# A change to a kernel

A Trainium2 kernel in Tile. Each change is traced through the code before it is run; then its result is given, and at the end why.

## The inputs

From the reference program:

~~~python
D_MODEL = 1024
BATCH = 1
SEQ = 1024
DEPTH = 1
DEC_BATCH = 1
DEC_SEQ = 1024
PAST_LEN = 128
HEAD_DIM = 64
N_HEADS_A = D_MODEL // (2 * HEAD_DIM)
N_HEADS_B = D_MODEL // (2 * HEAD_DIM)
N_KV_B = N_HEADS_B // 4
WIDTH_A = N_HEADS_A * HEAD_DIM
WIDTH_B = N_HEADS_B * HEAD_DIM
MIX_WIDTH = WIDTH_A + WIDTH_B
KV_WIDTH_B = N_KV_B * HEAD_DIM
IN_COLS = 3 * WIDTH_A + WIDTH_B + 2 * KV_WIDTH_B
IN_SPLITS = (WIDTH_A, 2 * WIDTH_A, 3 * WIDTH_A, 3 * WIDTH_A + WIDTH_B, 3 * WIDTH_A + WIDTH_B + KV_WIDTH_B)
DILATED_PATTERNS = ((128, 1), (512, 4), (2048, 16))
N_MEM = 256
N_HEADS_MEM = 4
HEAD_DIM_MEM = D_MODEL // N_HEADS_MEM
D_FF = 2816
CONV_W = 3
GRID_W = 64
ROPE_THETA = 10000.0
Q_BLOCK = 128
LN_EPS = 1e-5
RMS_EPS = 1e-6
kernel_name = 'hybrid_dilated_axial_gqa_encoder'
_first_inputs = setup_inputs
_narrow_inputs = setup_inputs
~~~

The reference program's inputs, by name, type and shape:

~~~text
x_prompt: float32 [1, 1024, 1024]
x_sample: float32 [1, 1024, 1024]
mem_prompt: float32 [1, 256, 1024]
mem_sample: float32 [1, 256, 1024]
w_in: float32 [1, 1024, 2304]
q_norm_g: float32 [1, 64]
k_norm_g: float32 [1, 64]
out_norm_a: float32 [1, 512]
out_norm_b: float32 [1, 512]
w_o: float32 [1, 1024, 1024]
ln1_g: float32 [1, 1024]
ln1_b: float32 [1, 1024]
wc_q: float32 [1, 1024, 1024]
wc_k: float32 [1, 1024, 1024]
wc_v: float32 [1, 1024, 1024]
wc_o: float32 [1, 1024, 1024]
ln2_g: float32 [1, 1024]
ln2_b: float32 [1, 1024]
w_up: float32 [1, 1024, 5632]
conv_w: float32 [1, 3, 2816]
conv_b: float32 [1, 2816]
w_down: float32 [1, 2816, 1024]
ln3_g: float32 [1, 1024]
ln3_b: float32 [1, 1024]
~~~

## The kernel

This version passes the check below. Parts that the changes do not touch are left out, as marked.

~~~python
import itertools
import math
from contextlib import ExitStack
import numpy as np
import concourse.bass as bass
import concourse.tile as tile
from concourse import mybir
F32 = mybir.dt.float32
F32R = mybir.dt.float32r
AF = mybir.ActivationFunctionType
ALU = mybir.AluOpType
X = mybir.AxisListType.X
D = 1024
T = 1024
NT = 8
NMEM = 256
DFF = 2816
NFF = DFF // 128
ALPHA = 2.0 ** 0.25
LN_EPS = 1e-5
RMS_EPS = 1e-6
BIG = 1.0e30
def _angles(pos, dim):
    inv = np.float32(10000.0) ** (-np.arange(0, dim, 2, dtype=np.float32) / np.float32(dim))
    ang = pos.astype(np.float32)[:, None] * inv.astype(np.float32)[None, :]
    return np.cos(ang).astype(np.float32), np.sin(ang).astype(np.float32)
# ... lines 27 to 57 left out
def bcast_rows(ap, n):
    return bass.AP(tensor=ap.tensor, offset=ap.offset, ap=[[0, 128], [1, n]])
class Trunk:
    def __init__(self, ctx, tc, a, taps=None):
        self.ctx, self.tc, self.nc, self.a = ctx, tc, tc.nc, a
        self.taps = taps or {}
        nc = self.nc
        P = lambda name, bufs=1, **k: ctx.enter_context(tc.tile_pool(name=name, bufs=bufs, **k))
        self.dram = P("dram", 1, space=bass.MemoryType.DRAM)
        self.const = P("const")
        self.resid = P("resid", 2, side="right")
        self.raw = P("raw", 3, side="right")
        self.small = P("small", 4, side="right")
        self.psum = P("psum", 2, space=bass.MemoryType.PSUM)
        self.flip = 0
    def pA(self):
        return self.psum.tile([128, 1024], F32, name="pS")
    def at_slot(self, i, shape):
        return self.slots[i].tile(shape, F32R, name="t8")
    def wtile(self, name="cs"):
        return self.wk.tile([128, 512], F32, name=name)
    def pT(self):
        return self.psum.tile([128, 512], F32, name="pT")
    def pO(self):
        return self.psum.tile([128, 512], F32, name="pO")
    def pB(self):
        self.flip ^= 1
        return self.pT() if self.flip else self.pO()
    def copy(self, out, in_, scale=None):
        if scale is None:
            self.nc.scalar.activation(out, in_, AF.Copy)
        else:
            self.nc.scalar.activation(out, in_, AF.Copy, scale=scale)
    def split(self, hi, lo, src):
        self.copy(hi, src)
        self.dve_mark = self.nc.vector.tensor_sub(lo, src, hi.bitcast(F32))
    def hsplit(self, hi, lo, src):
        self.wsplit(hi, lo, src, True)
    def wsplit(self, hi, lo, raw, act=False, dve=False):
        nc = self.nc
        if act:
            self.copy(hi, raw)
        else:
            nc.gpsimd.tensor_scalar(hi, raw, 1.0, 0.0, op0=ALU.mult, op1=ALU.add)
        return (nc.vector if dve else nc.gpsimd).tensor_sub(lo, raw, hi.bitcast(F32))
    def mm3(self, out, sh, sl, mh, ml, start, stop):
        mm = self.nc.tensor.matmul
        mm(out, sh, mh, start=start, stop=False)
        mm(out, sh, ml, start=False, stop=False)
        mm(out, sl, mh, start=False, stop=stop)
    def dma(self, out, in_, more=False):
        with ExitStack() as es:
            for i in ([self.sp_last] if self.sp_last else []) + ([self.hold.pop(0)] if self.hold and not more else []):
                es.enter_context(self.tc.issue_after(i.ins))
            self.sp_last = self.nc.sync.dma_start(out, in_)
    def rpow(self, out, ms):
        self.nc.gpsimd.tensor_tensor(out, ms, self.neghalf[:, :1].to_broadcast(list(ms.shape)), op=ALU.pow)
    def constants(self):
        nc, a, const = self.nc, self.a, self.const
        self.ident = const.tile([128, 128], F32, name="ident")
        nc.scalar.dma_start(self.ident, a["ident"])
        self.ln2c = const.tile([128, 2, 8], F32, name="ln2c")
        nc.scalar.dma_start(self.ln2c, a["ln2c"])
        self.neghalf = const.tile([128, 1], F32, name="neghalf")
        nc.vector.memset(self.neghalf, -0.5)
    def conv_constants(self):
        nc, a, const = self.nc, self.a, self.const
        cw = const.tile([128, 128], F32, name="cw")
        nc.vector.memset(cw, 0.0)
        for j in range(3):
            nc.sync.dma_start(cw[j * NFF:(j + 1) * NFF], a["conv_w"][0, j].rearrange("(f c) -> f c", c=128))
        nc.sync.dma_start(cw[3 * NFF:4 * NFF], a["conv_b"][0].rearrange("(f c) -> f c", c=128))
        p = self.pB()
        nc.tensor.transpose(p[:, :128], cw, self.ident)
        self.cwt = const.tile([128, 4, NFF], F32, name="cwt")
        nc.vector.tensor_copy(self.cwt.rearrange("p j f -> p (j f)"), p[:, :4 * NFF])
    def mem_in(self, xl):
        nc, a = self.nc, self.a
        mm = [self.resid.tile([128, 2, 2, 2, 512], F32R, name="mT", tag="res") for _ in range(2)]
        self.mT = mT = [mm[i // 2][:, i % 2] for i in range(4)]
        for i in range(4):
            m = xl.tile([128, 2, 512], F32, name="xt")
            nc.sync.dma_start(m, a["memT"][:, 2 * i:2 * i + 2])
            self.split(mT[i][:, :, 0], mT[i][:, :, 1], m)
    def cross_prep(self, G, U):
        nc, a, tc = self.nc, self.a, self.tc
        with ExitStack() as es:
            P = lambda name, bufs, side="left": es.enter_context(
                tc.tile_pool(name=name, bufs=bufs, side=side, reuse_waits="tile"))
# ... lines 147 to 152 left out
            def colblock(w, dt):
                r = self.raw.tile([128, 8, 128], F32, name="raw")
                nc.sync.dma_start(r, a[w][0].rearrange("(k p) c -> p k c", p=128)[:, :, dt * 128:(dt + 1) * 128])
                return r
            def proj(w, dt, scale):
                r = colblock(w, dt)
                t = next(wp).tile([128, 2, 8, 128], F32R, name="wcs")
# ... lines 160 to 164 left out
                o = kp.tile([128, 2, 512], F32R, name="kvT")
# ... lines 166 to 169 left out
            for h in range(4):
                kt, wq = [], []
                for d in range(2):
                    dt = 2 * h + d
                    kt.append(proj("wc_k", dt, -0.0625))
                    r = self.raw.tile([128, D], F32, name="raw")
                    self.marks.append(nc.sync.dma_start(r, a["wc_qT"][dt * 128:(dt + 1) * 128]))
                    t = next(wp).tile([128, 2, 1024], F32R, name="wcs")
                    self.split(t[:, 0], t[:, 1], r)
                    wq.append(t)
                for k in range(8):
# ... lines 181 to 184 left out
                    o = ev.tile([128, 512], F32, name="gev", tag="cev")
# ... lines 186 to 192 left out
            for h in range(4):
                vt, wo = [], []
                for d in range(2):
                    dt = 2 * h + d
                    vt.append(proj("wc_v", dt, 1.0))
                    r = self.raw.tile([128, D], F32, name="raw")
                    self.marks.append(nc.sync.dma_start(r, a["wc_o"][0, dt * 128:(dt + 1) * 128]))
                    t = next(wp).tile([128, 2, 1024], F32R, name="wcs")
                    self.wsplit(t[:, 0], t[:, 1], r)
                    wo.append(t)
                for g in range(2):
                    for mt in range(2):
                        c = slice(g * 256 + mt * 128, g * 256 + mt * 128 + 128)
                        for n in range(2):
# ... lines 207 to 211 left out
                            o = ev.tile([128, 512], F32, name="uev", tag="cev")
# ... lines 213 to 216 left out
                            self.last_out = nc.sync.dma_start(U[g][n, h * 2 + mt], o)
    def transpose_to(self, t8, k0, src, n):
        nc = self.nc
        p = self.pA()
        for k in range(n):
            nc.tensor.transpose(p[:, k * 128:(k + 1) * 128], src[:, k * 128:(k + 1) * 128], self.ident)
        v = p[:, :n * 128].rearrange("p (k c) -> p k c", k=n)
        self.split(t8[:, 0, k0:k0 + n], t8[:, 1, k0:k0 + n], v)
    def wload(self, src, n=512, fast=0, kps=range(4), after=None, tiles=None):
        out = []
        for kp in kps:
            r = self.raw.tile([128, 2, n], F32, name="raw")
            with self.tc.issue_after(after.ins) if after else ExitStack():
                self.w_dma = self.nc.sync.dma_start(r, src(kp))
            t = tiles[kp] if tiles else self.wts.tile([128, 2, 2, n], F32R, name="wts")
            self.wsplit(t[:, :, 0], t[:, :, 1], r, fast > 0, fast > 1 or (fast == 1 and kp % 2 == 0))
            out.append(t)
        return out
    def gemm(self, out, t8, w, ks=range(8)):
        for k in ks:
            wk = w[k // 2]
            self.mm3(out, t8[:, 0, k], t8[:, 1, k], wk[:, k % 2, 0], wk[:, k % 2, 1], k == 0, k == 7)
    def phase_in(self, g, S, tabd):
# ... lines 240 to 243 left out
        P = lambda name, bufs=1, side="right": es.enter_context(
            self.tc.tile_pool(name=name, bufs=bufs, side=side, reuse_waits="tile"))
        xl, tabp, wk, vs, t1p = P("xl", 2, "left"), [P("tab0"), P("tab1")], P("rope", 2), P("vs", 3), P("t1p", 4)
        xT = []
        def x_in(ct):
            xt = xl.tile([128, 8, 128], F32, name="xt")
            t8 = self.t8.tile([128, 2, 8, 128], F32R, name="t8")
# ... lines 251 to 261 left out
        tabs = [tabp[i].tile([128, 4, 8, 64], F32, name="tabs") for i in range(2)]
        def load_tabs():
            for i in range(2):
                if g:
                    nc.sync.dma_start(tabs[i], tabd[:, 4 * i:4 * i + 4])
                    continue
                with self.tc.issue_after(self.w_dma.ins):
                    for j in range(0, 4, 2):
                        nc.sync.dma_start(tabs[i][:, j:j + 2], a["tabs"][:, 4 * i + j:4 * i + j + 2])
        def gain_tabs():
            for q, gn in ((0, "q_norm_g"), (1, "k_norm_g")):
                gt = tabp[1].tile([128, 64], F32, name=f"gt{q}")
# ... lines 274 to 285 left out
        def rope(p, nh, ct, tab, half):
            nb = 64 // (2 * half)
            pv = p.rearrange("p (h b s e) -> p h b s e", h=nh, b=nb, s=2)
            t1 = t1p.tile([128, 512], F32, name="t1")[:, :nh * 64]
            t2 = wk.tile([128, 512], F32, name="t2")[:, :nh * 64]
# ... lines 291 to 301 left out
        def headnorm(p, t1, nh):
            sq = wk.tile([128, 512], F32, name="t2")[:, :nh * 64]
            nc.scalar.activation(sq, p, AF.Square)
            ss = self.small.tile([128, 8], F32, name="ss")[:, :nh]
            nc.vector.reduce_sum(ss, sq.rearrange("p (h e) -> p h e", h=nh), axis=X)
            nc.vector.tensor_scalar(ss, ss, 1.0 / 64, RMS_EPS, op0=ALU.mult, op1=ALU.add)
            self.rpow(ss, ss)
            tv = t1.rearrange("p (h e) -> p h e", h=nh)
            nc.gpsimd.tensor_mul(tv, tv, ss[:, :, None].to_broadcast([128, nh, 64]))
        def va_out(p, ct):
            v = t1p.tile([128, 512], F32, name="t1")
            self.copy(v, p)
            for m in range(2):
                d = S["va"][ct * 128 + 64 * m:ct * 128 + 64 * m + 64].rearrange("(r l) c -> l r c", r=4)
                nc.sync.dma_start(d, v[64 * m:64 * m + 64])
        def vb_out(p, ct):
            v = vs.tile([128, 2, 2, 64], F32R, name="vs1", bufs=3)
            self.split(v[:, :, 0], v[:, :, 1], p.rearrange("p (h e) -> p h e", h=2))
            nc.sync.dma_start(S["vb"][ct * 128:(ct + 1) * 128], v.bitcast(F32))
        def qk_out(t1, n, dst, ct, perm):
# ... lines 322 to 325 left out
            v = vs.tile([128, 2, n, 128], F32R, name=f"vs{n}", bufs=2 if n > 1 else 3)
# ... lines 327 to 335 left out
        todo = []
        for ch in range(5):
# ... lines 338 to 359 left out
            elif ch == 4 and g:
                w4 = self.resid.tile([128, 4, 2, 2, 256], F32R, name="res")
# ... lines 362 to 395 left out
    def attention(self, g, S):
        nc, a = self.nc, self.a
        es = ExitStack()
        P = lambda name, bufs=1: es.enter_context(
            self.tc.tile_pool(name=name, bufs=bufs, reuse_waits="tile"))
# ... lines 401 to 411 left out
        turn = {}
        def slot(pools):
            i = turn[id(pools)] = turn.get(id(pools), -1) + 1
            return pools[i % len(pools)]
# ... lines 416 to 419 left out
        phase = mk.tile([128, 2, 256], F32, name="phase")
        band = mk2.tile([128, 3, 256], F32, name="band")
        gain = {}
        def gain_loads():
            for nme in ("out_norm_a", "out_norm_b"):
                gain[nme] = gn.tile([128, 512], F32, name=nme)
                self.dma(gain[nme], bcast_rows(a[nme], 512))
        o1s = self.resid.tile([128, 8, 512], F32, name="res")
        o2s = self.resid.tile([128, 8, 512], F32, name="res")
        st1 = stp.tile([128, 8, 2, 8], F32, name="st1")
        st2 = stp.tile([128, 8, 2, 8], F32, name="st2")
        def q_load(src, h, i):
            q = qp[i].tile([128, 1024], F32R, name="qst")
            for l in range(2):
                self.dma(q[64 * l:64 * l + 64].bitcast(F32), src[64 * (h % 2):64 * (h % 2) + 64, l, h // 2], l == 1)
            return q
        def k_load(src, h, i):
            k = kp[i].tile([128, 2, 1024], F32R, name="kst")
            for u in range(2):
                self.dma(k[64 * u:64 * u + 64].bitcast(F32), src[64 * (h % 2):64 * (h % 2) + 64, :, h // 2])
            return k
        def psplit(hi, lo, p, pool):
            if pool:
                r = op.tile([128, 512], F32, name="praw")
                self.copy(r, p)
                r = r.rearrange("p (a c) -> p a c", a=4)
                self.pool_mark = self.wsplit(hi, lo, r)
            else:
                self.split(hi, lo, p.rearrange("p (a c) -> p a c", a=4))
        hd = {}
        def a_loads(h):
# ... lines 451 to 453 left out
            e["qc"] = qcp.tile([128, 4, 256], F32R, name="qc")
# ... lines 455 to 463 left out
            e["v1"] = slot(v1p).tile([128, 8, 128], F32, name="v1")
            self.dma(e["v1"], S["vc"][:, hs].rearrange("(n p) c -> p n c", p=128))
            v2 = e["v2"] = slot(v2p).tile([128, 11, 128], F32, name="v2")
# ... lines 467 to 470 left out
        def a_unit(h, kind, u):
            e = {}
            def qk():
# ... lines 474 to 488 left out
                s = e["s"] = sp.tile([128, 4, 256], F32, name="s")
# ... lines 490 to 500 left out
            def tp():
                s = e["s"]
                pt = e["pt"] = ptp.tile([128, 4, 2, 128], F32, name="pta", tag="pt")
# ... lines 504 to 528 left out
            def pv2():
                pass
            return qk, tp, pv1, pv2
        cmb = {}
        def combine_head():
            o1v = S["o1"].rearrange("(l r) c -> l r c", r=4)
            s1v = S["s1"].rearrange("(l r) c -> l r c", r=4)
            for b in range(2):
                nc.sync.dma_start(s1v[b * 128:(b + 1) * 128], st1[:, b:8:2].rearrange("p t s h -> p t (s h)"))
                nc.sync.dma_start(o1v[b * 128:(b + 1) * 128], o1s[:, b:8:2])
            st1n = stp.tile([128, 8, 2, 8], F32, name="st1n")
            nc.sync.dma_start(st1n.rearrange("p t s h -> p t (s h)"), S["s1"].rearrange("(t p) c -> p t c", p=128))
            cmb["st1n"] = st1n
        def combine_weights():
            st1n = cmb["st1n"]
            mn, w1, w2, dd, t = (stp.tile([128, 8, 8], F32, name=n) for n in ("mn", "w1", "w2", "dd", "t"))
# ... lines 545 to 556 left out
        def rmsnorm(o, gn):
            self.rmsnorm(o, gn, nm.tile([128, 512], F32, name="rsq"), sm.tile([128, 1], F32, name="rss"))
        def combine(ct):
            o1 = nm.tile([128, 512], F32, name="o1n")
            nc.sync.dma_start(o1, S["o1"][ct * 128:(ct + 1) * 128])
            v1_ = o1.rearrange("p (h e) -> p h e", h=8)
            v2_ = o2s[:, ct].rearrange("p (h e) -> p h e", h=8)
            with self.tc.issue_after(self.pool_mark.ins), self.tc.issue_after(self.dve_mark.ins):
                combine_rows(ct, o1, v1_, v2_)
        def combine_rows(ct, o1, v1_, v2_):
            nc.gpsimd.tensor_mul(v1_, v1_, cmb["w1"][:, ct, :, None].to_broadcast([128, 8, 64]))
            nc.vector.tensor_mul(v2_, v2_, cmb["w2"][:, ct, :, None].to_broadcast([128, 8, 64]))
            nc.gpsimd.tensor_add(o2s[:, ct], o2s[:, ct], o1)
            rmsnorm(o2s[:, ct], gain["out_norm_a"])
        bd = {}
        def b_loads(kv):
            if kv == 0:
                bd["v"] = slot(v2p).tile([128, 8, 2, 128], F32R, name="v2")
                self.dma(bd["v"].bitcast(F32), S["vb"].rearrange("(t p) h u e -> p t h (u e)", p=128))
                bd["ob"] = self.resid.tile([128, 8, 512], F32, name="res")
            bd["ks", kv] = k_load(S["kb"], kv, 2 * kv)
        def b_q(h):
            bd["qs", h] = q_load(S["qb"], h, (h + 2) % 8)
        def b_unit(cp, h, cc):
            ct = 2 * cp + cc
            key = (cp, h)
            def qk():
                q, ks = bd["qs", h], bd["ks", h // 4]
                if cc == 0:
                    bd["den", key] = sm.tile([128, 2], F32, name="den")
# ... lines 587 to 592 left out
                mn = sm.tile([128, 1], F32, name="mn")
                nc.vector.tensor_reduce(mn, p, axis=X, op=ALU.min)
                s = bd["s", ct, h] = sp.tile([128, 1024], F32, name="s")
                nc.scalar.activation(s, p, AF.Exp, bias=mn, scale=-1.0, accum_out=bd["den", key][:, cc:cc + 1])
            def tp():
                s = bd.pop(("s", ct, h))
                if cc == 0:
                    bd["pt", key] = [ptp.tile([128, 8, 2, 128], F32R, name="ptb", tag="pt") for _ in range(2)]
                hi, lo = bd["pt", key]
                for half in range(2):
                    p = self.pT()
                    for c in range(4):
                        k = half * 4 + c
                        nc.tensor.transpose(p[:, c * 128:(c + 1) * 128], s[:, k * 128:(k + 1) * 128], self.ident)
                    kk = slice(half * 4, half * 4 + 4)
                    psplit(hi[:, kk, cc], lo[:, kk, cc], p, half == 1 and (cp, h) < (3, 5))
            def pv1():
                if cc == 0:
                    return
                hl = bd.pop(("pt", key))
                po = self.pO()
                for k in range(8):
                    for l in range(2):
                        nc.tensor.matmul(po[:, :256], bd["v"][:, k, h // 4], hl[l][:, k].rearrange("p a b -> p (a b)"),
                                         start=k == 0 and l == 0, stop=k == 7 and l == 1)
                ot = bd["ot", key] = op.tile([128, 2, 256], F32, name="ot")
                self.copy(ot[:64, 1], po[64:, :256])
                nc.vector.tensor_add(ot[:64, 0], po[:64, :256], ot[:64, 1])
            def pv2():
# ... lines 622 to 624 left out
                rd = sm.tile([128, 2], F32, name="rd")
# ... lines 626 to 638 left out
        def at(i, f, *args):
            hooks.setdefault(i, []).append((f, args))
# ... lines 641 to 651 left out
        for ct in range(NT):
# ... lines 653 to 670 left out
    def rmsnorm(self, o, gn, sq, ss):
        nc = self.nc
        nc.scalar.activation(sq, o, AF.Square, accum_out=ss)
        nc.vector.tensor_scalar(ss, ss, 1.0 / 512, RMS_EPS, op0=ALU.mult, op1=ALU.add)
        self.rpow(ss, ss)
        nc.vector.scalar_tensor_tensor(o, o, ss, gn, op0=ALU.mult, op1=ALU.mult)
    def ln_load(self, i):
        nc, a = self.nc, self.a
        g = self.lnp.tile([128, D], F32, name="lng")
        b = self.lnp.tile([128, D], F32, name="lnb")
        nc.sync.dma_start(g, bcast_rows(a[f"ln{i}_g"], D))
        nc.sync.dma_start(b, bcast_rows(a[f"ln{i}_b"], D))
        return g, b
    def layernorm(self, y, gb, cut=0):
        nc = self.nc
        mv = self.small.tile([128, 2], F32, name="bmv")
        rs = self.small.tile([128, 2], F32, name="brs")
        st = self.small.tile([128, 2, 6], F32, name="bst")
        for j in range(2):
            nc.vector.bn_stats(st[:, j], y[:, j * 512:(j + 1) * 512])
        nc.vector.bn_aggr(mv, st)
        nc.vector.tensor_scalar_add(rs[:, 0:1], mv[:, 1:2], LN_EPS)
        self.rpow(rs[:, 0:1], rs[:, 0:1])
        l, r = slice(0, cut), slice(cut, D)
        if cut:
            nc.vector.scalar_tensor_tensor(y[:, l], y[:, l], mv[:, 0:1], gb[0][:, l],
                                           op0=ALU.subtract, op1=ALU.mult)
        nc.vector.tensor_scalar(rs[:, 1:2], mv[:, 0:1], rs[:, 0:1], -1.0, op0=ALU.mult, op1=ALU.mult)
        nc.scalar.activation(y[:, r], y[:, r], AF.Identity, bias=rs[:, 1:2], scale=rs[:, 0:1])
        last = nc.gpsimd.tensor_mul(y[:, r], y[:, r], gb[0][:, r])
        if cut:
            last = nc.gpsimd.tensor_add(y[:, r], y[:, r], gb[1][:, r])
            nc.vector.scalar_tensor_tensor(y[:, l], y[:, l], rs[:, 0:1], gb[1][:, l], op0=ALU.mult, op1=ALU.add)
        else:
            nc.vector.tensor_add(y, y, gb[1])
        return last
    def standardize(self, out, y, st):
        nc = self.nc
        mv = self.small.tile([128, 2], F32, name="bmv")
        rs = self.small.tile([128, 2], F32, name="brs")
        nc.vector.bn_aggr(mv, st)
        nc.vector.tensor_scalar_add(rs[:, 0:1], mv[:, 1:2], LN_EPS)
        self.rpow(rs[:, 0:1], rs[:, 0:1])
        nc.vector.tensor_scalar(rs[:, 1:2], mv[:, 0:1], rs[:, 0:1], -1.0, op0=ALU.mult, op1=ALU.mult)
        nc.scalar.activation(out, y, AF.Identity, bias=rs[:, 1:2], scale=rs[:, 0:1])
    def phase_mid(self, g, S, o2s, ob, G, U, yD):
        nc, a = self.nc, self.a
        es = ExitStack()
        P = lambda name, bufs=1: es.enter_context(
            self.tc.tile_pool(name=name, bufs=bufs, side="right", reuse_waits="tile"))
        esl = ExitStack()
        self.lnp = esl.enter_context(self.tc.tile_pool(name="lnp", bufs=1, side="right", reuse_waits="tile"))
# ... lines 723 to 725 left out
        gain = self.raw.tile([128, 512], F32, name="raw")
        self.dma(gain, bcast_rows(a["out_norm_b"], 512))
        gb = self.ln_load(1)
        mT = []
        def m_t(ct):
            if ct >= NT - 2:
                self.rmsnorm(ob[:, ct], gain, wtile(),
                             self.small.tile([128, 1], F32, name="rss"))
            t8 = self.at_slot(len(mT), [128, 2, 8, 128])
            self.transpose_to(t8, 0, o2s[:, ct], 4)
            self.transpose_to(t8, 4, ob[:, ct], 4)
            mT.append(t8)
        for ct in range(2):
            m_t(ct)
        y = [self.resid.tile([128, 4, D], F32, name="res") for _ in range(2)]
        yt = lambda ct: y[ct // 4][:, ct % 4]
        x1T = []
        after = []
# ... lines 744 to 765 left out
        def btile(i):
            bt[i] = [self.at_slot(j, [128, 4, 512]) for j in home[i]]
        def block(i, j, src, pool=False):
            c = slice(j * 128, j * 128 + 128)
            (self.hsplit if pool else self.split)(bt[i][0][:, :, c], bt[i][1][:, :, c], src.rearrange("p (k t) -> p k t", k=4))
# ... lines 771 to 773 left out
        def sums(j):
            add, sub = [(nc.vector if j > 1 else nc.gpsimd).__getattribute__(o) for o in ("tensor_add", "tensor_sub")]
            b11, b21, b12, b22 = rawq(0, 0, j), rawq(1, 0, j), rawq(0, 1, j), rawq(1, 1, j)
            t3, t2, t1 = [wtile(n) for n in ("cs", "xr", "cs")]
            t4 = wtile("xr") if j else self.mx.tile([128, 512], F32, name="t4")
# ... lines 779 to 789 left out
        def late(i, bs):
            btile(i)
            for b in bs:
                block(i, b, kept.pop() if i == 4 else rawq(*quarter[i], b), i == 3)
        def x2t(ct, xs, p=None):
            p = self.pA() if p is None else p
            for k in range(8):
                nc.tensor.transpose(p[:, k * 128:(k + 1) * 128], xs[:, k * 128:(k + 1) * 128], self.ident)
            for k in range(8):
                o, i = yt(ct)[:, k * 128:(k + 1) * 128], p[:, k * 128:(k + 1) * 128]
                if k > 3:
                    nc.vector.tensor_scalar(o, i, self.ln2c[:, 0, k:k + 1], self.ln2c[:, 1, k:k + 1],
                                            op0=ALU.mult, op1=ALU.add)
                else:
                    nc.scalar.activation(o, i, AF.Identity, bias=self.ln2c[:, 1, k:k + 1],
                                         scale=self.ln2c[:, 0, k:k + 1])
            j = ct // 2
            if ct % 2 == 0:
                if j == 3:
                    block(1, 3, rawq(0, 0, 3))
                    block(2, 3, rawq(1, 0, 3))
                return
            if j == 0:
                for i in (6, 7, 5):
                    btile(i)
            if j == 1:
                late(4, (0,))
            sums(j)
            if j == 2:
                late(1, (0, 1, 2))
            if j == 3:
                block(3, 3, rawq(1, 1, 3))
        todo = [(self.transpose_to, (x1T[c], 0, yt(c), 8)) for c in after]
        def drain(keep):
            while len(todo) > keep:
                f, args = todo.pop(0)
                f(*args)
        pT = [[], []]
        for n in range(2):
            w = self.wload(lambda kp: G[g][n, 2 * kp:2 * kp + 2].rearrange("k p c -> p k c"), fast=1)
            for ct in range(NT):
# ... lines 831 to 835 left out
                mn = self.small.tile([128, 2], F32, name="cmn")
                nc.vector.tensor_reduce(mn, p.rearrange("p (h k) -> p h k", h=2), axis=X, op=ALU.min)
                s = wtile()
                den = self.small.tile([128, 2], F32, name="cden")
# ... lines 840 to 849 left out
        for n in range(2):
            tiles = [self.at_slot(10 + kp, [128, 2, 2, 512]) for kp in range(2)] if n == 0 else []
            tiles += [self.wts.tile([128, 2, 2, 512], F32R, name="wts") for _ in range(4 - len(tiles))]
            wu.append(self.wload(lambda kp: U[g][n, 2 * kp:2 * kp + 2].rearrange("k p c -> p k c"), fast=1,
                                 tiles=tiles))
        st = {}
        for n, ct in [(n, ct) for j in range(NT // 2) for n in range(2) for ct in (2 * j, 2 * j + 1)]:
            if n == 0:
                st[ct] = self.small.tile([128, 2, 6], F32, name="bst")
# ... lines 859 to 873 left out
            if n == 1:
                xs = self.raw.tile([128, D], F32, name="raw")
# ... lines 876 to 881 left out
    def up_sums(self, f, temps):
        nc = self.nc
        w_up = self.a["w_up"][0].rearrange("(k p) c -> p k c", p=128)
        raw = []
        for col in (f * 128, DFF + f * 128):
            r = self.raw.tile([128, 8, 128], F32, name="raw")
            nc.sync.dma_start(r, w_up[:, :, col:col + 128])
            raw.append(r)
        a11, a12, a21, a22 = raw[0][:, :4], raw[0][:, 4:], raw[1][:, :4], raw[1][:, 4:]
        s1, s2, s3 = [t.rearrange("p (k c) -> p k c", k=4) for t in temps]
# ... lines 892 to 895 left out
    def up_sums0(self):
        self.spare = []
        self.sums0 = self.up_sums(0, [self.mx.tile([128, 512], F32, name=f"s{i}") for i in range(3)])
    def up_weights(self, f, dve=(6, 7, 5, 3)):
        src = self.up_sums(f, [self.wtile(n) for n in ("cs", "xr", "cs")]) if f else self.sums0
        w = {}
        for i in (6, 1, 7, 5, 2, 4, 3):
            if i == 3:
                src[3] = self.wtile("xr").rearrange("p (k c) -> p k c", k=4)
                self.nc.gpsimd.tensor_sub(src[3], src[2], src[6])
            if not self.spare:
                t = self.wts.tile([128, 2, 2, 4, 128], F32R, name="wts")
                self.spare.extend([t[:, 0], t[:, 1]])
            w[i] = self.spare.pop(0)
            self.wsplit(w[i][:, 0], w[i][:, 1], src[i], True, i in dve)
        return w
    def ffn_up(self, B, todo, hD):
        nc, a = self.nc, self.a
        es = ExitStack()
        P = lambda name, bufs=1: es.enter_context(
            self.tc.tile_pool(name=name, bufs=bufs, side="right", reuse_waits="tile"))
        dp = P("ffd", 2)
        ORDER = (6, 1, 7, 5, 2, 4, 3)
# ... lines 919 to 921 left out
        def begin(f):
            e = Tile_()
            e.w = ready.pop(0)
            u = self.resid.tile([128, 4096], F32, name="res") if f < 2 else sets[f % 2]
            if f < 2:
                sets.append(u)
            e.c, e.v = u[:, :T], u[:, T:2 * T]
            e.s1, e.u2, e.u3 = [u[:, 2 * T + 512 * i:2 * T + 512 * i + 512] for i in range(3)]
            if f == 0:
                pair.extend([self.pA(), self.pA()])
            p = pair[f] if f < 2 else self.pA()
            e.bank = {1: p[:, :512], 6: p[:, 512:], 7: self.pT(), 5: self.pO()}
            for i, j in ((2, 1), (4, 7), (3, 5)):
                e.bank[i] = e.bank[j]
            return e
        sets, pair = [], []
        def prod(e, i, hf=None):
            cs = slice(0, 512) if hf is None else slice(256 * hf, 256 * hf + 256)
            w, b, p = e.w[i], B[i], e.bank[i][:, cs]
            for k in range(4):
                for x, l in ((0, 0), (0, 1), (1, 0)):
                    nc.tensor.matmul(p, w[:, x, k], b[l][:, k, cs], start=i in (1, 6, 7, 5) and k + x + l == 0,
                                     stop=k == 3 and x == 1, skip_group_check=True)
            q = lambda t: t[:, cs].rearrange("p (j t) -> p j t", t=128)
            js = slice(0, 4) if hf is None else slice(2 * hf, 2 * hf + 2)
            half = lambda t, o: t.rearrange("p (j o t) -> p j o t", j=4, o=2)[:, js, o]
            add = nc.vector.tensor_add
            if i == 1:
                self.copy(e.s1[:, cs], p)
            if i == (6 if hf == 1 else 1):
                add(e.u2[:, cs], e.s1[:, cs], e.bank[6][:, cs])
            if i == (1 if hf == 0 else 7):
                add(e.u3[:, cs], e.u2[:, cs], e.bank[7][:, cs])
            if i == (1 if hf == 0 else 5):
                add(half(e.v, 1), q(e.u3), q(e.bank[5]))
            if i == 2:
                self.copy(half(e.c, 0), q(e.bank[2]))
            elif i == 4:
                add(half(e.v, 0), q(e.u2), q(e.bank[4]))
            elif i == 3:
                add(half(e.c, 1), q(e.u2), q(e.bank[3]))
        def end(e, f):
            c, v = e.c, e.v
            d = dp.tile([128, T], F32, name="d")
            cw = lambda j: self.cwt[:, j, f:f + 1]
            nc.scalar.activation(d, c, AF.Identity, bias=cw(3), scale=cw(1))
            nc.vector.scalar_tensor_tensor(d[:, 1:], c[:, :T - 1], cw(0), d[:, 1:], op0=ALU.mult, op1=ALU.add)
            nc.vector.scalar_tensor_tensor(d[:, :T - 1], c[:, 1:], cw(2), d[:, :T - 1], op0=ALU.mult, op1=ALU.add)
            nc.scalar.activation(d, d, AF.Gelu)
            nc.vector.tensor_mul(d, d, v)
            nc.sync.dma_start(hD[f], d)
        def x2t():
            if todo:
                fn, args = todo.pop(0)
                fn(*args, pair[1])
        self.hs, self.wd = [], []
        last = None
        ready = [weights(0, (6, 1, 7, 5, 2, 4, 3))]
        for f in range(NFF):
            e = begin(f)
            if f == 0:
# ... lines 983 to 987 left out
                x2t()
                ready.append(weights(1))
                for i in (1, 6, 7, 5, 2, 4, 3):
                    prod(e, i, 1)
            else:
                for i in ORDER:
                    prod(e, i)
                    if last and i == 7:
                        end(*last)
                    if i == 5 and f < NFF - 1:
                        ready.append(weights(f + 1))
                    if f == NFF - 1 and i in (7, 5, 2):
                        self.h_in(hD)
                        if i != 2:
                            self.wd_in(0)
# ... lines 1003 to 1005 left out
    def h_in(self, hD):
        f = len(self.hs)
        r = self.raw.tile([128, T], F32, name="raw")
        self.nc.sync.dma_start(r, hD[f])
        h = self.at_slot((12, 13, 4, 8, 0, 1, 2, 6, 10, 11, 3, 7, 5, 9, 12, 13, 4, 6, 10, 11, 3, 7)[f], [128, 2, T])
        self.split(h[:, 0], h[:, 1], r)
        self.hs.append(h)
    def wd_in(self, n, slot=None):
        f = 2 * len(self.wd)
        r = self.raw.tile([128, 2, 512], F32, name="raw")
        self.nc.sync.dma_start(r, self.a["w_down"][0][f * 128:(f + 2) * 128, n * 512:(n + 1) * 512]
                               .rearrange("(j p) c -> p j c", p=128))
        t = self.at_slot(slot, [128, 2, 2, 512]) if slot else self.wts.tile([128, 2, 2, 512], F32R, name="wts")
        self.wsplit(t[:, :, 0], t[:, :, 1], r)
        self.wd.append(t)
    def ffn_down(self, B, yD, hD, out):
        nc, a = self.nc, self.a
        es = ExitStack()
        self.lnp = es.enter_context(self.tc.tile_pool(name="lnp", bufs=1, side="right", reuse_waits="tile"))
        gb = self.ln_load(2)
        y = [self.resid.tile([128, 4, D], F32, name="res") for _ in range(2)]
        for i in range(2):
            nc.sync.dma_start(y[i], yD[4 * i:4 * i + 4].rearrange("c p d -> p c d"))
        yt = lambda ct: y[ct // 4][:, ct % 4]
        K0 = 12
        hs = self.hs
        def mm(p, f, ct, w, start, stop):
            cs = slice(ct * 128, ct * 128 + 128)
            h, t = hs[f], w[f // 2]
            self.mm3(p, h[:, 0, cs], h[:, 1, cs], t[:, f % 2, 0], t[:, f % 2, 1], start, stop)
        def evac(p, ct, n, first):
            v = yt(ct)[:, n * 512:(n + 1) * 512]
            if first:
                nc.vector.scalar_tensor_tensor(v, v, ALPHA, p, op0=ALU.mult, op1=ALU.add)
            else:
                nc.vector.tensor_add(v, v, p)
        for lo, hi, n in ((0, K0, 0), (0, K0, 1), (K0, NFF, 0)):
            bank = []
            for _ in range(2):
                p = self.pA()
                bank += [p[:, :512], p[:, 512:], self.pT(), self.pO()]
            if (lo, n) != (0, 0):
                self.wd = [None] * (lo // 2)
            for f in range(lo, hi):
                if lo == n == 0 and 2 <= f < 2 + NT:
                    v = yt(f - 2)
                    nc.vector.tensor_mul(v, v, gb[0])
                    nc.vector.tensor_add(v, v, gb[1])
                if f % 2 == 0 and f // 2 >= len(self.wd):
                    self.wd_in(n)
                if n == 0:
                    while len(hs) <= f:
                        self.h_in(hD)
                elif len(hs) < NFF - 1 and len(hs) - 12 <= f - (3 if f > 4 else 0) and not 4 < f < 8:
                    self.h_in(hD)
                for ct in range(NT):
                    mm(bank[ct], f, ct, self.wd, f == lo, f == hi - 1)
            for ct in range(NT):
                evac(bank[ct], ct, n, lo == 0)
        gb = self.ln_load(3)
        self.wd = [None] * (K0 // 2)
        for f in range(K0, NFF, 2):
            self.wd_in(1, 2 if f == NFF - 2 else None)
        for ct in range(NT):
            p = self.pB()
            for f in range(K0, NFF):
                mm(p, f, ct, self.wd, f == K0, f == NFF - 1)
            evac(p, ct, 1, False)
            self.layernorm(yt(ct), gb, 896 if ct >= NT - 2 else 0)
            nc.scalar.dma_start(out[ct * 128:(ct + 1) * 128], yt(ct))
        es.close()
    def run(self, stages=None):
        nc, tc, a = self.nc, self.tc, self.a
        self.constants()
        dt = lambda name, shape: self.dram.tile(shape, F32, name=name)
        G = [dt(f"G{g}", [2, 8, 128, 512]) for g in range(2)]
        U = [dt(f"U{g}", [2, 8, 128, 512]) for g in range(2)]
        tabd = dt("tabd", [128, NT, 8, 64])
        stages = stages or ("in", "prep", "att", "mid", "ffn")
        dumps = {"G0": G[0], "U0": U[0]}
        for g in range(2):
            S = {"qa": dt(f"qa{g}", [128, 2, 4, T]), "ka": dt(f"ka{g}", [128, 2, 4, T]),
                 "va": dt(f"va{g}", [T, 512]), "vc": dt(f"vc{g}", [T, 512]), "vb": dt(f"vb{g}", [T, 2, 2, 64]),
                 "qb": dt(f"qb{g}", [128, 2, 4, T]), "kb": dt(f"kb{g}", [128, 2, 1, T]),
                 "o1": dt(f"o1{g}", [T, 512]), "s1": dt(f"s1{g}", [T, 16])}
            dumps.update({k + str(g): v for k, v in S.items()})
            def gemm_pools(es, n8):
                P = lambda name, bufs, side="left": es.enter_context(
                    tc.tile_pool(name=name, bufs=bufs, side=side, reuse_waits="tile"))
                self.wts = P("wts", 6)
                if n8 == 8:
                    self.t8 = P("t8", n8)
                else:
                    self.slots = [P(f"t8_{i}", 1) for i in range(n8)]
                    self.wk = P("wk", 2, "right")
            with ExitStack() as es:
                gemm_pools(es, 8)
                if "in" in stages:
                    self.phase_in(g, S, tabd)
            if g == 0 and "prep" in stages:
                self.cross_prep(G, U)
            if "att" in stages:
                o2s, ob = self.attention(g, S)
                if "oa" in self.taps:
                    nc.sync.dma_start(self.taps["oa"].rearrange("(t p) c -> p t c", p=128), o2s)
                    nc.sync.dma_start(self.taps["ob"].rearrange("(t p) c -> p t c", p=128), ob)
            with ExitStack() as es:
                gemm_pools(es, 14)
                if "mid" in stages:
                    yD, hD = dt(f"yD{g}", [NT, 128, D]), dt(f"hD{g}", [NFF, 128, T])
                    B, todo = self.phase_mid(g, S, o2s, ob, G, U, yD)
                if "ffn" in stages:
                    self.ffn_up(B, todo, hD)
                    self.ffn_down(B, yD, hD, a["out0" if g == 0 else "out1"])
            if stages[-1] != "ffn":
                break
        for k, v in self.taps.items():
            if k in dumps:
                nc.sync.dma_start(v, dumps[k])
def trunk(tc, aps, taps=None, stages=None):
    with ExitStack() as ctx:
        Trunk(ctx, tc, aps, taps).run(stages)
_INS = ["x_prompt", "x_sample", "mem_prompt", "mem_sample", "w_in", "q_norm_g", "k_norm_g", "out_norm_a", "out_norm_b",
        "w_o", "ln1_g", "ln1_b", "wc_q", "wc_k", "wc_v", "wc_o", "ln2_g", "ln2_b", "w_up", "conv_w", "conv_b",
        "w_down", "ln3_g", "ln3_b"]
def kernel(**inputs):
    import concourse.bacc as _bacc
# ... lines 1133 to 1143 left out
    aps = {n: nc.dram_tensor(n, v.shape, mybir.dt.from_np(v.dtype), kind="ExternalInput").ap()
           for n, v in arrays.items()}
    for i in range(2):
        aps[f"out{i}"] = nc.dram_tensor(f"out{i}", (T, D), F32, kind="ExternalOutput").ap()
# ... lines 1148 to 1152 left out
~~~

## The check

Each version is built for the chip and then run in the instruction-level simulator with its race detector on. The run must end, and the outputs must be finite and agree with the reference within bounds. A version can fail by a data race, a semaphore race, a deadlock, NaN or inf, wrong values, a read of memory that it has not written, or a refusal by the build. The simulator fills memory that was never written with NaN and refuses most reads of bytes that still belong to an earlier tile. Tile gives a tile its slot at its first write; tiles of one tag take their slots in the order in which the code first writes them, while other ready work may be reordered; a deadlock over slots is found when the kernel is built.

## Change 1, to the kernel above

~~~diff
--- before.py
+++ after.py
@@ -681,12 +681,13 @@
         nc.sync.dma_start(g, bcast_rows(a[f"ln{i}_g"], D))
         nc.sync.dma_start(b, bcast_rows(a[f"ln{i}_b"], D))
         return g, b
-    def layernorm(self, y, gb, cut=0):
+    def layernorm(self, y, gb, cut=0, st=None):
         nc = self.nc
         mv = self.small.tile([128, 2], F32, name="bmv")
         rs = self.small.tile([128, 2], F32, name="brs")
-        st = self.small.tile([128, 2, 6], F32, name="bst")
-        for j in range(2):
+        js = (0,) if st is not None else (0, 1)
+        st = self.small.tile([128, 2, 6], F32, name="bst") if st is None else st
+        for j in js:
             nc.vector.bn_stats(st[:, j], y[:, j * 512:(j + 1) * 512])
         nc.vector.bn_aggr(mv, st)
         nc.vector.tensor_scalar_add(rs[:, 0:1], mv[:, 1:2], LN_EPS)
@@ -909,7 +910,7 @@
             w[i] = self.spare.pop(0)
             self.wsplit(w[i][:, 0], w[i][:, 1], src[i], True, i in dve)
         return w
-    def ffn_up(self, B, todo, hD):
+    def ffn_up(self, g, B, todo, hD, hS, wD):
         nc, a = self.nc, self.a
         es = ExitStack()
         P = lambda name, bufs=1: es.enter_context(
@@ -934,7 +935,7 @@
             for i, j in ((2, 1), (4, 7), (3, 5)):
                 e.bank[i] = e.bank[j]
             return e
-        sets, pair = [], []
+        sets, pair, ds = [], [], []
         def prod(e, i, hf=None):
             cs = slice(0, 512) if hf is None else slice(256 * hf, 256 * hf + 256)
             w, b, p = e.w[i], B[i], e.bank[i][:, cs]
@@ -969,12 +970,26 @@
             nc.vector.scalar_tensor_tensor(d[:, :T - 1], c[:, 1:], cw(2), d[:, :T - 1], op0=ALU.mult, op1=ALU.add)
             nc.scalar.activation(d, d, AF.Gelu)
             nc.vector.tensor_mul(d, d, v)
-            nc.sync.dma_start(hD[f], d)
+            ds.append(d)
+            if f % 2:
+                j, (d0, d1) = f // 2, ds
+                ds.clear()
+                a11, a21, a12, a22 = d0[:, :512], d0[:, 512:], d1[:, :512], d1[:, 512:]
+                s1, s2, s4 = sets[1][:, 3584:], sets[0][:, 3584:], e.u3
+                nc.gpsimd.tensor_add(s1, a21, a22)
+                nc.sync.dma_start(hD[j, 1], d1)
+                nc.gpsimd.tensor_sub(a21, a11, a21)
+                nc.sync.dma_start(hD[j, 0], d0)
+                nc.vector.tensor_sub(s2, s1, a11)
+                nc.vector.tensor_sub(s4, a12, s2)
+                for i, t in enumerate((s1, s2, s4)):
+                    nc.sync.dma_start(hS[j, i], t)
         def x2t():
             if todo:
                 fn, args = todo.pop(0)
                 fn(*args, pair[1])
-        self.hs, self.wd = [], []
+        self.ds, self.dr = [], []
+        self.down_src(hD, hS, wD)
         last = None
         ready = [weights(0, (6, 1, 7, 5, 2, 4, 3))]
         for f in range(NFF):
@@ -996,29 +1011,60 @@
                         end(*last)
                     if i == 5 and f < NFF - 1:
                         ready.append(weights(f + 1))
-                    if f == NFF - 1 and i in (7, 5, 2):
-                        self.h_in(hD)
-                        if i != 2:
-                            self.wd_in(0)
+                    if i == 5 and g == 0 and f % 2:
+                        self.down_sums(f // 2, wD)
+                    if f == NFF - 1 and i in (7, 5, 2, 4, 3):
+                        self.d_in(g)
             last = (e, f)
         end(*last)
         es.close()
-    def h_in(self, hD):
-        f = len(self.hs)
-        r = self.raw.tile([128, T], F32, name="raw")
-        self.nc.sync.dma_start(r, hD[f])
-        h = self.at_slot((12, 13, 4, 8, 0, 1, 2, 6, 10, 11, 3, 7, 5, 9, 12, 13, 4, 6, 10, 11, 3, 7)[f], [128, 2, T])
-        self.split(h[:, 0], h[:, 1], r)
-        self.hs.append(h)
-    def wd_in(self, n, slot=None):
-        f = 2 * len(self.wd)
-        r = self.raw.tile([128, 2, 512], F32, name="raw")
-        self.nc.sync.dma_start(r, self.a["w_down"][0][f * 128:(f + 2) * 128, n * 512:(n + 1) * 512]
-                               .rearrange("(j p) c -> p j c", p=128))
-        t = self.at_slot(slot, [128, 2, 2, 512]) if slot else self.wts.tile([128, 2, 2, 512], F32R, name="wts")
-        self.wsplit(t[:, :, 0], t[:, :, 1], r)
-        self.wd.append(t)
-    def ffn_down(self, B, yD, hD, out):
+    SEVEN = (1, 2, 6, 5, 7, 3, 4)
+    NK = NFF // 2
+    def down_src(self, hD, hS, wD):
+        w = self.a["w_down"][0].rearrange("(j o p) c -> p j o c", p=128, o=2)
+        l, r = slice(0, 512), slice(512, D)
+        hv, sv, tv = [t.rearrange("j i p c -> p j i c") for t in (hD, hS, wD)]
+        self.hsrc = {1: hv[:, :, 0, l], 2: hv[:, :, 1, l], 6: sv[:, :, 1], 5: sv[:, :, 0],
+                     7: hv[:, :, 0, r], 3: sv[:, :, 2], 4: hv[:, :, 1, r]}
+        self.wsrc = {1: w[:, :, 0, l], 2: w[:, :, 1, l], 6: tv[:, :, 1, r], 5: tv[:, :, 0, l],
+                     7: tv[:, :, 0, r], 3: w[:, :, 1, r], 4: tv[:, :, 1, l]}
+    def down_sums(self, j, wD):
+        nc = self.nc
+        r = []
+        for o in range(2):
+            t = self.raw.tile([128, D], F32, name="raw")
+            nc.sync.dma_start(t, self.a["w_down"][0][(2 * j + o) * 128:(2 * j + o + 1) * 128])
+            r.append(t)
+        b11, b12, b21, b22 = r[0][:, :512], r[0][:, 512:], r[1][:, :512], r[1][:, 512:]
+        nc.gpsimd.tensor_sub(b11, b12, b11)
+        nc.gpsimd.tensor_sub(b12, b22, b12)
+        nc.sync.dma_start(wD[j, 0], r[0])
+        nc.gpsimd.tensor_sub(b22, b22, b11)
+        nc.gpsimd.tensor_sub(b21, b21, b22)
+        nc.sync.dma_start(wD[j, 1], r[1])
+    def d_in(self, g):
+        nc = self.nc
+        s = len(self.ds)
+        m, k = divmod(s, self.NK)
+        i = self.SEVEN[m]
+        if not self.dr:
+            n = 1 if s < 5 else min(2, self.NK - k)
+            if s < 5:
+                r = self.raw.tile([128, 1, 2, 512], F32, name="raw")
+            else:
+                r = self.wts.tile([128, 2, 2, 512], F32, name="wts")
+            for x, src in enumerate((self.hsrc[i], self.wsrc[i])):
+                nc.sync.dma_start(r[:, :n, x], src[:, k:k + n])
+            self.dr = [r[:, x] for x in range(n)]
+        r = self.dr.pop(0)
+        ring = (12, 13, 4, 6, 10, 11, 3, 7, 5, 9) + ((8, 0, 1, 2) if g else ())
+        first = (12, 13, 4, 8, 0, 1, 2, 6, 10, 11, 3, 7, 5, 9)
+        t = self.at_slot(first[s] if s < 14 else ring[(s - 14) % len(ring)], [128, 2, 2, 512])
+        self.copy(t[:, 0], r)
+        for x, e in enumerate((nc.gpsimd, nc.vector)):
+            e.tensor_sub(t[:, 1, x], r[:, x], t[:, 0, x].bitcast(F32))
+        self.ds.append(t)
+    def ffn_down(self, g, yD, out):
         nc, a = self.nc, self.a
         es = ExitStack()
         self.lnp = es.enter_context(self.tc.tile_pool(name="lnp", bufs=1, side="right", reuse_waits="tile"))
@@ -1027,52 +1073,63 @@
         for i in range(2):
             nc.sync.dma_start(y[i], yD[4 * i:4 * i + 4].rearrange("c p d -> p c d"))
         yt = lambda ct: y[ct // 4][:, ct % 4]
-        K0 = 12
-        hs = self.hs
-        def mm(p, f, ct, w, start, stop):
-            cs = slice(ct * 128, ct * 128 + 128)
-            h, t = hs[f], w[f // 2]
-            self.mm3(p, h[:, 0, cs], h[:, 1, cs], t[:, f % 2, 0], t[:, f % 2, 1], start, stop)
-        def evac(p, ct, n, first):
+        pa = [self.pA() for _ in range(2)]
+        sets = [[p[:, n * 512:n * 512 + 512] for p in pa for n in range(2)],
+                [self.pT(), self.pO(), self.pT(), self.pO()]]
+        goal = {1: (0, 0, True), 2: (0, 0, False), 6: (0, 1, True), 5: (1, 1, True), 7: (1, 1, False),
+                3: (0, 1, False), 4: (1, 0, True)}
+        stats = {}
+        def mm(p, m, k, q):
+            i, t = self.SEVEN[m], self.ds[m * self.NK + k]
+            c = slice(q * 128, q * 128 + 128)
+            for x, l in ((0, 0), (0, 1), (1, 0)):
+                nc.tensor.matmul(p, t[:, x, 0, c], t[:, l, 1], start=i in (1, 2, 5) and k + x + l == 0,
+                                 stop=k == self.NK - 1 and x == 1, skip_group_check=True)
+        def evac(i, q, p):
+            th, n, first = goal[i]
+            ct = 4 * th + q
             v = yt(ct)[:, n * 512:(n + 1) * 512]
             if first:
                 nc.vector.scalar_tensor_tensor(v, v, ALPHA, p, op0=ALU.mult, op1=ALU.add)
             else:
                 nc.vector.tensor_add(v, v, p)
-        for lo, hi, n in ((0, K0, 0), (0, K0, 1), (K0, NFF, 0)):
-            bank = []
-            for _ in range(2):
-                p = self.pA()
-                bank += [p[:, :512], p[:, 512:], self.pT(), self.pO()]
-            if (lo, n) != (0, 0):
-                self.wd = [None] * (lo // 2)
-            for f in range(lo, hi):
-                if lo == n == 0 and 2 <= f < 2 + NT:
-                    v = yt(f - 2)
+            if i == 7:
+                stats[ct] = self.small.tile([128, 2, 6], F32, name="bs7")
+                nc.vector.bn_stats(stats[ct][:, 1], v)
+        def finish(ct):
+            self.layernorm(yt(ct), gb, 896 if g and ct >= NT - 2 else 0, stats.get(ct))
+            nc.scalar.dma_start(out[ct * 128:(ct + 1) * 128], yt(ct))
+        for m, i in enumerate(self.SEVEN):
+            bank = sets[m % 2]
+            if i == 4:
+                gb = self.ln_load(3)
+                if g:
+                    while len(self.ds) < 7 * self.NK:
+                        self.d_in(g)
+                    for q in range(4):
+                        for k in range(self.NK):
+                            mm(bank[q], m, k, q)
+                        finish(q)
+                        evac(i, q, bank[q])
+                        finish(4 + q)
+                    break
+            for k in range(self.NK):
+                s = m * self.NK + k
+                while len(self.ds) < min(s + 7, 7 * self.NK):
+                    self.d_in(g)
+                if m < 2 and 2 <= k < 6:
+                    v = yt(4 * m + k - 2)
                     nc.vector.tensor_mul(v, v, gb[0])
                     nc.vector.tensor_add(v, v, gb[1])
-                if f % 2 == 0 and f // 2 >= len(self.wd):
-                    self.wd_in(n)
-                if n == 0:
-                    while len(hs) <= f:
-                        self.h_in(hD)
-                elif len(hs) < NFF - 1 and len(hs) - 12 <= f - (3 if f > 4 else 0) and not 4 < f < 8:
-                    self.h_in(hD)
-                for ct in range(NT):
-                    mm(bank[ct], f, ct, self.wd, f == lo, f == hi - 1)
-            for ct in range(NT):
-                evac(bank[ct], ct, n, lo == 0)
-        gb = self.ln_load(3)
-        self.wd = [None] * (K0 // 2)
-        for f in range(K0, NFF, 2):
-            self.wd_in(1, 2 if f == NFF - 2 else None)
-        for ct in range(NT):
-            p = self.pB()
-            for f in range(K0, NFF):
-                mm(p, f, ct, self.wd, f == K0, f == NFF - 1)
-            evac(p, ct, 1, False)
-            self.layernorm(yt(ct), gb, 896 if ct >= NT - 2 else 0)
-            nc.scalar.dma_start(out[ct * 128:(ct + 1) * 128], yt(ct))
+                if i == 4 and k % 2 and k < 8:
+                    finish(k // 2)
+                for q in range(4):
+                    mm(bank[q], m, k, q)
+            for q in range(4):
+                evac(i, q, bank[q])
+        if not g:
+            for q in range(4):
+                finish(4 + q)
         es.close()
     def run(self, stages=None):
         nc, tc, a = self.nc, self.tc, self.a
@@ -1081,6 +1138,7 @@
         G = [dt(f"G{g}", [2, 8, 128, 512]) for g in range(2)]
         U = [dt(f"U{g}", [2, 8, 128, 512]) for g in range(2)]
         tabd = dt("tabd", [128, NT, 8, 64])
+        wD = dt("wD", [NFF // 2, 2, 128, D])
         stages = stages or ("in", "prep", "att", "mid", "ffn")
         dumps = {"G0": G[0], "U0": U[0]}
         for g in range(2):
@@ -1112,11 +1170,12 @@
             with ExitStack() as es:
                 gemm_pools(es, 14)
                 if "mid" in stages:
-                    yD, hD = dt(f"yD{g}", [NT, 128, D]), dt(f"hD{g}", [NFF, 128, T])
+                    yD = dt(f"yD{g}", [NT, 128, D])
+                    hD, hS = dt(f"hD{g}", [NFF // 2, 2, 128, T]), dt(f"hS{g}", [NFF // 2, 3, 128, 512])
                     B, todo = self.phase_mid(g, S, o2s, ob, G, U, yD)
                 if "ffn" in stages:
-                    self.ffn_up(B, todo, hD)
-                    self.ffn_down(B, yD, hD, a["out0" if g == 0 else "out1"])
+                    self.ffn_up(g, B, todo, hD, hS, wD)
+                    self.ffn_down(g, yD, a["out0" if g == 0 else "out1"])
             if stages[-1] != "ffn":
                 break
         for k, v in self.taps.items():
~~~

### Trace

1. Hunks in order.
 - `layernorm` gains `st=None`: a given stats tile means only `st[:, 0]` is computed.
 - `ffn_up` takes `g, hS, wD` and gains a list `ds`.
 - `end` pairs two `d` tiles, and writes `hD[j, 0..1]` and `hS[j, 0..2]` through the tails of `sets` and `e.u3`.
 - The f loop adds `down_sums` (tag `raw`, DRAM `wD`) and five `d_in` calls.
 - `h_in`/`wd_in` become `down_src`, `down_sums`, `d_in` (tags `raw`, `wts`, slots `t8_i`).
 - `ffn_down` becomes seven products over two sets of four PSUM banks, with a new `small` tag `bs7`.
 - `run` allocates `wD`, and reshapes `hD` to [11,2,128,1024] beside `hS` [11,3,128,512].

2. Layernorm. Is a half of `st` read unwritten? `stats[ct]` is made only for `i == 7`, whose goal is (1, 1), so ct is 4 to 7, and `[:, 1]` is filled there. `finish(4 + q)` fills `[:, 0]`. For ct 0 to 3, `stats.get(ct)` is None and both halves are computed. Columns 512 and up of ct 4–7 get their last evacuation at product 7 (first at 5), so the early statistic is of the final value. Four `bs7` tiles are live together, against four bufs. Growth is a few hundred bytes; the total cannot be formed.

3. `end`, first trips. At f=1, `end` runs for f=0: `ds=[d]`, and `f % 2` is 0. At f=2 it runs for f=1: `j, (d0, d1) = f // 2, ds` unpacks before `ds.clear()`, j=0. At the last, `end(*last)` after the loop has f=21, j=10. Does d0's slot survive? `dp` has two bufs; d0 and d1 hold both, and the next `d` takes the slot of whichever is free first, after that tile's store and its additions or subtractions. No later `d` is needed to release them, so no cycle.

4. Are the scratch areas free? `u` has 4096 columns: c to 1024, v to 2048, s1/u2/u3 to 3584. The tail 3584:4096 is used by nothing else printed. `s4 = e.u3` belongs to odd f, so it is `sets[1]`. Its last reader, `add(half(e.v, 1), ...)`, is traced earlier, and the next writer is f+2. Tile orders that writer behind the `hS` store. `sets[1]` exists, since `begin(1)` precedes the first odd `end`.

5. In-place order. `s1 = a21 + a22` reads a21 before `tensor_sub(a21, a11, a21)` overwrites it; both are on GpSimd, SBUF only, and Tile orders the overwrite behind the read. `hD[j, 0]` is stored after the overwrite and so carries a11 | a11−a21. d1 is never overwritten. S2 = s1−a11, and S4 = a12−S2 on VectorE.

6. `down_sums`: b11 becomes T1 = B12−B11; b12 becomes T3 = B22−B12; `wD[j,0]` = T1 | T3. Then b22 becomes T2 = B22−T1, b21 becomes B21−T2, and `wD[j,1]` = (B21−T2) | T2. `b12` is overwritten only after b11 used it, and b22 only after b12 used it. It runs for odd f at `i == 5`, j 0 to 10, with g=0 only. `wD` is allocated once before the g loop, so g=1 reads g=0's bytes.

7. Source maps. Products: 1 = A11·B11, 2 = A12·B21, 6 = S2·T2 (`sv[:, :, 1]`, `tv 1 r`), 5 = S1·T1, 7 = S3·T3, 3 = S4·B22, 4 = A22·(B21−T2). The shapes agree: hv is [128,11,2,1024], a slice `[:, k:k+n]` is [128,n,512], and `r[:, :n, x]` is the same.

8. PSUM sums. Sets alternate by `m % 2`.
 - sets[0]: P1 (start), P6, P7, P4 accumulate: P1; P1+P6; P1+P6+P7; then plus P4.
 - sets[1]: P2 (start), P5 (start), P3: P2; P5; P5+P3.
 - C11 = P1 + P2.
 - C12 = (P1+P6) + (P5+P3).
 - C22 = P5 + (P1+P6+P7).
 - C21 = P1+P6+P7+A22(B21−T2).
 These are Winograd's forms. Each quarter has `first` True once (products 1, 6, 5, 4), so ALPHA·y enters once.

9. Does a start clear another group's bits? `pa` gives four banks, two pT and two pO four more; each q owns a whole bank of 512 fp32. The Trainium skill's PSUM page says `first_mm` clears the bank's bits over the written quadrants, and a matmul without it adds where bits are set. P6 has no start and its bits were set by P1; nothing else starts in that bank. The same page allows a synchronised read of a partial sum, and Tile supplies that wait between evacuation and the next matmul.

10. `d_in` indices. s=0..4 come from `ffn_up`, k=0..4, `raw` tile [128,1,2,512] = 4 KiB, like the other raw tiles. s=5: n=min(2,6)=2; pairs (5,6), (7,8), (9,10). s=11: m=1, k=0, pairs until k=10 with n=1, where only `r[:, :1]` is written and only that is kept in `dr`. Last s=76: m=6, k=10. At s=4, j=4 of `hD` was stored with f=9, well before f=21; k=10 is fetched in `ffn_down`, after the final `end`.

11. Slots. s=14 takes ring[0]=12, held by s=0, and is issued at product step 8. s=17 takes 6, held by s=7, at step 11. A middle trip for g=0, s=40, takes ring[6]=3, last held by s=30, at step 34. Every old holder has been read by then. For g=1 at `i == 4`, all 77 are loaded first: s=66 to 76 are 11 live tiles in a ring of 14, distinct; s=76 takes index 6, last s=62, read in m=5. No cycle. Do slots 8 and 0 at f=21 wait on B? `home` is left out; if they do, they wait on PE reads that need nothing from `d_in`.

12. Raw and wts tags. At f=21 raw order, for g=0, is s0, two `down_sums` rows, s1 onwards; each is freed by copies and subtractions or by stores, and no product of f=21 reads any of these. `wts`: 22·7 = 154 halves, 77 whole tiles, so none is left half used when s=5 takes one; 8 KiB in both uses.

13. Operands. GpSimd touches only SBUF (`r`, `t`, `d`, `sets`). VectorE reads at most one PSUM input in `evac`. The split copy is ScalarE to F32R, and the remainder goes to `t[:, 1, x]`. Matmul: stationary [128,128], moving [128,512], one bank out.

14. `ffn_down` order. gb(2) is applied to `yt(0..3)` in m=0 and `yt(4..7)` in m=1, each before its first evacuation (m=0, and m=3 for ct 4–7). gb(3) is requested at m=6, when the single `lnp` slots have no readers left. For g=0, `finish(0..3)` at k=1,3,5,7 follows product 3, so those rows are complete. For g=1, `finish(q)` likewise, and `finish(4+q)` follows `evac(4, q)`.

15. Forecast: no fault follows from the printed lines. The riskiest new access is P6, P7 and P4 accumulating onto banks already evacuated; `start=i in (1, 2, 5)` with whole-bank ownership closes it. The remaining doubt is the unformed SBUF total and the unseen `home` table. The version is expected to pass.

Verdict before the run: it passes the check (chance of passing: 84 in 100).

### Result

The version passed the check. It also gave the right result on a Trainium2 chip.

## Why change 1 passed

A near version deadlocked:

~~~text
DeadlockException: Deadlock detected!
Tile bst_14314 (needed by I-14315, InstBNStats from kernel.py::691) is waiting for a slot of tag 'bst' (without tag= or offset=, a tile's tag is its name) of pool 'small' (bufs=4); all of that tag's slots are held by bst_14076, bst_14079, bst_14082, bst_14085.
Tile pO_14986 (needed by I-14987, InstMatmult from kernel.py::105) is waiting for a slot of tag 'pO' (without tag= or offset=, a tile's tag is its name) of pool 'psum' (bufs=2); all of that tag's slots are held by pO_14806, pO_14886.
[cut]
~~~

From that version to this one:

~~~diff
--- before.py
+++ after.py
@@ -1095,5 +1095,5 @@
                 nc.vector.tensor_add(v, v, p)
             if i == 7:
-                stats[ct] = self.small.tile([128, 2, 6], F32, name="bst")
+                stats[ct] = self.small.tile([128, 2, 6], F32, name="bs7")
                 nc.vector.bn_stats(stats[ct][:, 1], v)
         def finish(ct):
~~~

The easiest place to break is the early statistic of rows 4 to 7. At product 7 `evac` makes four tiles, one per ct, and each lives until `finish(4 + q)`. Before that, `finish(q)`, for q from 0 to 3, calls `layernorm` with `stats.get(ct)` None, so each asks `self.small` for its own `bst`; that pool has bufs 4. The line that keeps this right is `stats[ct] = self.small.tile([128, 2, 6], F32, name="bs7")`. The default tag is the name, so the four long-lived tiles fill the `bs7` slots and leave the `bst` slots to the short-lived ones.

The near version differs only in that name. Its message has `bst_14314`, needed by an `InstBNStats`, waiting while `bst_14076`, `bst_14079`, `bst_14082` and `bst_14085` hold all four slots; as the renamed tile is the only difference, the holders are the product 7 tiles, and the waiter is likely that of `finish(0)`. The holders' last readers, the `bn_aggr` calls of `finish(4 + q)`, are first writes of `bmv` tiles; tiles of one tag are first written in code order, so they come after the `bmv` of `finish(0)`, which needs the waiter, and no slot is ever freed. The `pO_14986` wait is likely a consequence of the stall.

The deciding rule, tiles of one tag sharing `bufs` slots, is printed in the message. In the kernel before the change, `layernorm` made and consumed its own `bst` in one call. `phase_mid` does hold a `bst` across another's request, but its loop makes them two at a time (`for ct in (2 * j, 2 * j + 1)`), against four slots.

The trace in hindsight. The forecast was right. Step 2 decided it for the slots: "Four `bs7` tiles are live together, against four bufs." It stopped there and did not go on to say that `finish(0)` needs a `bst` while those four are held, which is what the separate name protects. Step 11 left slots 8 and 0 open on the left-out `home` table, and steps 2 and 15 left the SBUF total unformed; the successful build and run settle both.

To carry over. When a change makes some tiles of a pool live across later requests, count the slots per tag: check that a short-lived tile asked for in between does not share the tag of long-lived tiles that already fill its bufs.
